# A change to a kernel

A Trainium2 kernel in raw Bass. Each change is traced through the code before it is run; then its result is given, and at the end why.

## The inputs

From the reference program:

~~~python
D_MODEL = 1024
BATCH = 1
SEQ = 256
DEPTH = 2
DEC_BATCH = 8
DEC_SEQ = 4
PAST_LEN = 1024
PAGE_SIZE = 128
N_A_LAYERS = DEPTH // 2
N_B_LAYERS = DEPTH - N_A_LAYERS
EPS = 1e-6
NEG = -1e30
CHUNK = 128
D_AV = 2 * D_MODEL
A_GROUPS = 8
A_GROUP_DIM = D_AV // A_GROUPS
HEAD_DIM = 64
WINDOWS = (128, 512, 2048)
DILATIONS = (1, 4, 16)
N_GROUPS_B = len(WINDOWS)
HPG = 4
N_HEADS_B = N_GROUPS_B * HPG
ATT_W = N_HEADS_B * HEAD_DIM
PEER_HEADS = 8
N_KEYS = 128
N_EXPERTS = N_KEYS * N_KEYS
D_QUERY = 256
D_HALF = D_QUERY // 2
PEER_TOPK = 16
PEER_BLOCK = 256
kernel_name = "yoco_gmlp_dilated_peer_step"
_drawn_inputs = setup_inputs
def setup_inputs(seed: int = 0) -> dict:
    key = jax.random.key(seed)
    ks = jax.random.split(key, 24)
    f32 = jnp.float32
    def nrm(k, shape, scale):
        return jax.random.normal(k, shape, f32) * scale
    def gain(k, shape):
        return 1.0 + 0.05 * jax.random.normal(k, shape, f32)
    lens = [min(w, PAST_LEN) for w in WINDOWS]
    return {
        'x_prompt': nrm(ks[0], (BATCH, SEQ, D_MODEL), 1.0),
        'x_sample': nrm(ks[1], (DEC_BATCH, DEC_SEQ, D_MODEL), 1.0),
        'cache_kv_w128': nrm(ks[2], (DEC_BATCH, lens[0], 2, HPG, HEAD_DIM), 1.0),
        'cache_kv_w512': nrm(ks[3], (DEC_BATCH, lens[1], 2, HPG, HEAD_DIM), 1.0),
        'cache_kv_w2048': nrm(ks[4], (DEC_BATCH, lens[2], 2, HPG, HEAD_DIM), 1.0),
        'a_norm': gain(ks[5], (N_A_LAYERS, D_MODEL)),
        'a_w_in': nrm(ks[6], (N_A_LAYERS, D_MODEL, 2 * D_AV), D_MODEL ** -0.5),
        'a_v_norm': gain(ks[7], (N_A_LAYERS, D_AV)),
        'a_w_s': nrm(ks[8], (N_A_LAYERS, A_GROUPS, CHUNK, CHUNK), 0.5 * CHUNK ** -0.5),
        'a_b_s': 1.0 + 0.1 * jax.random.normal(ks[9], (N_A_LAYERS, A_GROUPS, CHUNK), f32),
        'a_w_out': nrm(ks[10], (N_A_LAYERS, D_AV, D_MODEL), D_AV ** -0.5),
        'kv_norm': gain(ks[11], (D_MODEL,)),
        'w_kv': nrm(ks[12], (D_MODEL, 2 * ATT_W), D_MODEL ** -0.5),
        'b_norm': gain(ks[13], (N_B_LAYERS, D_MODEL)),
        'b_w_q': nrm(ks[14], (N_B_LAYERS, D_MODEL, ATT_W), D_MODEL ** -0.5),
        'b_w_o': nrm(ks[15], (N_B_LAYERS, ATT_W, D_MODEL), ATT_W ** -0.5),
        'ffn_norm': gain(ks[16], (DEPTH, D_MODEL)),
        'peer_w_q': nrm(ks[17], (DEPTH, D_MODEL, PEER_HEADS * D_QUERY), D_MODEL ** -0.5),
        'peer_sub_keys': nrm(ks[18], (DEPTH, 2, N_KEYS, D_HALF), D_HALF ** -0.5),
        'peer_u': nrm(ks[19], (DEPTH, N_EXPERTS, D_MODEL), D_MODEL ** -0.5),
        'peer_v': nrm(ks[20], (DEPTH, N_EXPERTS, D_MODEL), PEER_HEADS ** -0.5),
        'final_norm': gain(ks[21], (D_MODEL,)),
    }
def setup_inputs(seed=0):
    import zlib
    import numpy as np
    out = dict(_drawn_inputs(seed))
    spreads = {}
    factors = {'b_norm': 3.868}
    for name, (base, spread) in spreads.items():
        noise = np.random.default_rng([zlib.crc32(name.encode()), seed]).standard_normal(out[name].shape)
        drawn = base * np.exp(spread * noise) if base else spread * noise
        out[name] = __import__('jax').numpy.asarray(drawn.astype(out[name].dtype))
    for name, factor in factors.items():
        out[name] = (out[name] * factor).astype(out[name].dtype)
    return out
~~~

## The kernel

This version passes the check below. Parts that the changes do not touch are left out, as marked.

~~~python
from contextlib import ExitStack
import numpy as np
import concourse.bass as bass
from concourse import mybir
F32 = mybir.dt.float32
F16 = mybir.dt.float16
F32R = mybir.dt.float32r
U32 = mybir.dt.uint32
ACT = mybir.ActivationFunctionType
ALU = mybir.AluOpType
AXX = mybir.AxisListType.X
P = 128
D = 1024
DC = D // P
NPROMPT, NB, NS = 256, 8, 4
NSAMP = NB * NS
T = NPROMPT + NSAMP
TILES = [(0, 128), (128, 128), (256, 32)]
EPS = 1e-6
DAV = 2 * D
FC = DAV // P
AG = 8
# ... lines 23 to 26 left out
NK = 128
NQ = 4
EQ = NK // NQ
GT = 8
# ... lines 31 to 33 left out
WINDOWS_OF_GATES = [(0, 15), (3, 15), (0, 15), (0, 15)]
# ... lines 35 to 39 left out
NG, HPG, HD = 3, 4, 64
# ... lines 41 to 54 left out
NSC = SC_NEW + NG * NSAMP
TURNED = [1, 3, 7, 9, 10, 12, 13, 15]
SCOLS = sum(CK) + NG * NSAMP
BLK = 2048
R = 4
HBLK = BLK // 2
# ... lines 61 to 66 stand in the diff
          ("up", 3, None, (2, [], {h: [h] for h in range(8)})), ("down", 2, 3, None),
          ("down", 3, None, (3, [0, 1, 2], {0: [3], 1: [4, 5], 2: [6], 3: [7]}))]
BIG = -3.0e38
TO_ACT = [("v", 12), ("u", FC), ("s0", 9), ("U0", NK), ("kt", 4 * NB), ("s1", 9), ("U1", NK)]
TO_DVE = [("gate", FC), ("wo", DC), ("q0", HP), ("e0", 3), ("V0", NQ * DC),
          ("qb", AC), ("k", AC), ("sc", 2), ("ps", 24), ("ob", DC), ("q1", HP), ("e1", 3),
          ("V1", NQ * DC)]
MEAN_BANK = {1: 7, 2: 3, 3: 3, 4: 3, 5: 7}
def due(done, of, q):
    first, last = WINDOWS_OF_GATES[q]
    return min(GR, max(0, (16 * done - first * of) * GR // ((last - first) * of)))
def gated_after(q):
    out = {h: [] for h in range(EQ + 1)}
    for it in range(2):
# ... lines 81 to 87 left out
    at, out = 0, {}
# ... lines 89 to 92 left out
def build(nc, i, o):
    A0, D0 = starts(TO_ACT), starts(TO_DVE)
    with ExitStack() as ctx:
        def sem(name):
            return ctx.enter_context(nc.semaphore(name))
        cursor = {"at": (nc.sbuf_base + 31) // 32 * 32}
        def at_address(name, at, shape, dt=F32):
            return nc.alloc_sbuf_tensor_at(name, shape, dt, offset=at)
# ... lines 101 to 106 left out
        ring, ring_at = place("ring", [P, R, BLK])
        w_lo = at_address("w_lo", ring_at, [P, 2 * R, HBLK], F32R)
        wide, wide_at = place("wide", [P, 16 * T])
# ... lines 110 to 115 left out
        eh_hi = at_address("eh_hi", early_at, [P, DC, T], F32R)
        eh_lo = at_address("eh_lo", early_at + 4 * DC * T, [P, DC, T], F32R)
        ew_hi = at_address("ew_hi", early_at + 8 * DC * T, [P, HI_SLOTS, HBLK], F32R)
        C_lo = at_address("C_lo", big_at, [P, 2, EQ, T], F32R)
        stat, _ = place("stat", [P, 16])
# ... lines 121 to 129 left out
        hots, hots_at = place("hots", [P, 1664])
        work = at_address("work", hots_at, [P, 5632])
        C_hi, shared_at = place("C_hi", [P, EQ, T], F32R)
        cursor["at"] = hots_at + 4 * 5632
        hT, _ = place("hT", [P, DC, T])
# ... lines 135 to 138 left out
        cursor["at"] = max(cursor["at"], shared_at + 4 * EQ * T)
        assert cursor["at"] <= nc.sbuf_usable_end
        ps = ctx.enter_context(nc.psum_tensor("ps", [P, 8, 512], F32))
        def view(t, at, *shape, parts=P):
            n = int(np.prod(shape))
            v = t[0:parts, at:at + n]
            if len(shape) == 1:
                return v
            names = "abcd"[:len(shape)]
# ... lines 148 to 153 stand in the diff
        bss = view(big, DAV + AG * P, AG, NSAMP)
        wsp = view(big, 3328, AG, P)
        wss = view(big, 4352, AG, NSAMP)
        maskp = view(big, 4608, P)
        masks = view(big, 4736, NSAMP)
        iota = view(big, 15872, P)
# ... lines 160 to 162 left out
        S = view(big, EQ * T, HP, NK)
        cand = view(big, EQ * T + 2048, PH, TOP * TOP)
        eq = view(big, EQ * T + 4096, PH * TOP, TOP)
# ... lines 166 to 179 left out
        C = view(big, 0, 2, EQ, T)
# ... lines 181 to 194 left out
        PsN = view(wide, 4032, NG, NSAMP * HPG + 16)
# ... lines 196 to 203 left out
        gained_in_wide = squares_in_wide
        root_cols = warm[:, 5:8]
        hv = at_address("hv", hots_at, [P, DC, 2 * T], F32R)
        qn = slots[0:NSAMP].rearrange("p a b -> p (a b)")[:, 0:AW]
        landed = [sem(f"landed{r}") for r in range(R)]
        blocks_begun = sem("blocks_begun")
        x_loaded = [sem(f"x_loaded{k}") for k in range(NX)]
        consts_loaded, mix_loaded = sem("consts_loaded"), sem("mix_loaded")
        act_full, act_free = sem("act_full"), sem("act_free")
        dve_full, dve_free = sem("dve_full"), sem("dve_free")
        ones_set = sem("ones_set")
        x_ready = sem("x_ready")
# ... lines 216 to 221 stand in the diff
        hi_made, lo_made = sem("hi_made"), sem("lo_made")
        halves_begun = sem("halves_begun")
        ehi_made, elo_made, ehalves_begun = sem("ehi_made"), sem("elo_made"), sem("ehalves_begun")
        eh_hi_made, eh_lo_made = sem("eh_hi_made"), sem("eh_lo_made")
        h_hi_made, h_lo_made = sem("h_hi_made"), sem("h_lo_made")
        C_hi_made, C_lo_made = sem("C_hi_made"), sem("C_lo_made")
        sub_keys_loaded, sbias_loaded = sem("sub_keys_loaded"), sem("sbias_loaded")
        v_square, v_ready, ws_ready, ug_ready = sem("v_square"), sem("v_ready"), sem("ws_ready"), sem("ug_ready")
# ... lines 230 to 248 left out
        block = ctx.enter_context(nc.Block())
        @block.sync
        def _(sp):
# ... lines 252 to 255 left out
            for name in ("w_in_v", "w_in_u", "w_out", "peer_q0", "U0", "V0", "w_q", "w_k", "w_v",
# ... lines 257 to 260 left out
                if name.startswith("U"):
# ... lines 262 to 268 left out
                    for s, b0 in order:
                        with sp.Fori(0, per // R) as it:
                            for r in range(R):
                                sp.wait_ge(blocks_begun, it * R + (n + r - R + 2))
                                sp.dma_start(ring[:, r, :], s[it * R + (b0 + r)]).then_inc(landed[r], 16)
                        n += per
                    continue
                for b in range(src.shape[0]):
                    if n >= R:
                        sp.wait_ge(blocks_begun, n - R + 2)
                    sp.dma_start(ring[:, n % R, :], src[b]).then_inc(landed[n % R], 16)
                    n += 1
        @block.gpsimd
        def _(pool):
# ... lines 283 to 290 left out
            pool.dma_start(wsp, i["wsp"]).then_inc(mix_loaded, 16)
            pool.dma_start(wss[0:NSAMP], i["wss"]).then_inc(mix_loaded, 16)
            pool.dma_start(maskp, i["maskp"]).then_inc(mix_loaded, 16)
            pool.dma_start(masks[0:NSAMP], i["masks"]).then_inc(mix_loaded, 16)
            pool.wait_ge(v_ready, 1)
            pool.dma_start(o["a_v_prompt"], v[:, 1, :]).then_inc(av_saved, 16)
            pool.dma_start(o["a_v_sample"], v[0:NSAMP, 2, :]).then_inc(av_saved, 16)
# ... lines 298 to 309 left out
            pool.wait_ge(dve_free, D0["V0"] + 3 * DC)
# ... lines 311 to 321 left out
            pool.wait_ge(dve_free, D0["qb"] + AC)
            pool.memset(PsT[:, :, NSAMP * HPG:], 0.0).then_inc(pads_cleared, 1)
            pool.memset(PsN[:, :, NSAMP * HPG:], 0.0).then_inc(pads_cleared, 1)
            for b in range(NB):
                pool.wait_ge(act_free, A0["kt"] + 4 * (b + 1))
                load_cache(b, 1, vc_loaded)
            pool.wait_ge(dve_free, D0["k"] + AC)
# ... lines 329 to 331 left out
            pool.dma_start(o["v_sample"], av[0:NSAMP, 2, :]).then_inc(kv_saved, 16)
            for c in (0, DC // 2):
                pool.wait_ge(h_ready, 4 * DC + c + DC // 2)
                pool.dma_start(o["yT"][:, c:c + DC // 2, :], hT[:, c:c + DC // 2, :]).then_inc(out_done, 16)
# ... lines 336 to 339 left out
        def _(pe):
            state = {"block": 0, "half": 0}
            def arrived(n, i4=None, rounds=0):
                want = 16 * (n // R + 1)
                pe.wait_ge(landed[n % R], want if i4 is None else i4 * (16 * rounds) + want)
                return n % R
            def act_bank(stage, k):
                if k < 4:
                    if A0[stage] > 0:
                        pe.wait_ge(act_free, A0[stage])
                else:
                    pe.wait_ge(act_free, A0[stage] + k - 3)
                return k % 4
            def dve_bank(stage, k):
                if k < 4:
                    if D0[stage] > 0:
                        pe.wait_ge(dve_free, D0[stage])
                else:
                    pe.wait_ge(dve_free, D0[stage] + k - 3)
                return 4 + k % 4
            def mean_square(nth):
                if nth < 5:
                    pe.wait_ge(squares_added, nth)
                    pe.matmul(ps[:, MEAN_BANK[nth], 0:T], ones[:], rs[:, 1, :], start=True, stop=True).then_inc(mean_full, 1)
                    return
                src = hT
                for c in range(DC):
# ... lines 367 to 402 stand in the diff
                        pe.wait_ge(elo_made, e0 + h + 1 if it is None else it * 8 + (e0 + h + 1))
                        pe.wait_ge(dve_free, d0 + h - 3 if it is None else it * 8 + (d0 + h - 3))
                        for c in range(DC):
                            if it is None and h == 0:
                                pe.wait_ge(eh_lo_made, (layer + 1) * DC + c + 1)
                            at = slice(c * P, (c + 1) * P)
                            out = ps[:, 4 + h % 4, 0:T]
                            one = pe.matmul(out, ew_hi[:, h % HI_SLOTS, at], eh_hi[:, c, :], start=(c == 0), stop=False)
                            two = pe.matmul(out, ew_hi[:, h % HI_SLOTS, at], eh_lo[:, c, :], start=False, stop=False)
                            three = pe.matmul(out, w_lo[:, h % (2 * R), at], eh_hi[:, c, :],
                                              start=False, stop=(c == DC - 1))
                            if c == 0:
                                if h % 2 == 0:
                                    one.then_inc(blocks_begun, 1)
                                two.then_inc(ehalves_begun, 1)
                            if c == DC - 1:
                                three.then_inc(dve_full, 1)
                        if it is None and h == 1:
                            mean_square(2 + 2 * layer)
                eight(None)
# ... lines 423 to 431 left out
            for fg in range(4):
                if fg >= 2:
                    pe.wait_ge(act_free, 3 * (fg - 1))
                for hf in range(4):
                    n = 4 * fg + hf
                    pe.wait_ge(elo_made, n + 1)
                    for m, (t0, tn) in enumerate(TILES):
                        out = ps[0:tn, 3 * (fg % 2) + m, :]
                        for cc in range(2):
# ... lines 441 to 443 left out
                            at = slice(cc * 512, (cc + 1) * 512)
                            one = pe.matmul(out, value_weights(c, m, False), ew_hi[:, n % HI_SLOTS, at],
                                            start=(c == 0), stop=False)
                            two = pe.matmul(out, value_weights(c, m, False), w_lo[:, n % (2 * R), at],
                                            start=False, stop=False)
                            last = pe.matmul(out, value_weights(c, m, True), ew_hi[:, n % HI_SLOTS, at],
                                             start=False, stop=(c == DC - 1))
                            if m == 0 and cc == 0:
                                if n % 2 == 0:
                                    one.then_inc(blocks_begun, 1)
                                two.then_inc(ehalves_begun, 1)
                        if hf == 3:
                            last.then_inc(act_full, 1)
                    if n == 1:
                        mean_square(1)
                    if n == 3:
                        pe.wait_ge(root_made, 1)
                        for mm, (tt, tnn) in enumerate(TILES):
# ... lines 462 to 487 stand in the diff
                project_queries(layer)
                pe.wait_ge(dve_free, D0[f"q{layer}"] + HP)
                pe.wait_ge(sub_keys_loaded, 16 * (layer + 1))
                for m, (t0, tn) in enumerate(TILES):
                    for g4 in range(4):
                        if m < 2 or g4 == 0:
                            b = act_bank(f"s{layer}", 4 * m + g4)
                        rows = slice(0, P) if m < 2 else slice(32 * g4, 32 * g4 + tn)
                        for j in range(4):
                            hp = 4 * g4 + j
                            last = pe.matmul(ps[rows, b, j * NK:(j + 1) * NK], qT[:, hp, t0:t0 + tn],
                                             skT[:, layer, hp % 2, :], start=True, stop=True)
                        if m < 2 or g4 == 3:
                            last.then_inc(act_full, 1)
                def slot_transposes():
                    for m in range(3):
                        pe.wait_ge(slot_ready, layer + 1)
                        b = dve_bank(f"e{layer}", m)
# ... lines 506 to 513 left out
                        last.then_inc(dve_full, 1)
# ... lines 515 to 526 left out
                def up_whole(q):
                    n0 = state["block"]
                    k0 = A0[f"U{layer}"] + q * EQ
                    pe.wait_ge(act_free, A0[f"U{layer}"])
                    with pe.Fori(0, 2) as it:
                        for bl in range(8):
                            r = arrived(n0 + bl, it, 2)
                            for j in range(2 * bl, 2 * bl + 2):
                                pe.wait_ge(act_free, it * 16 + (k0 + j - 3))
                                for c in range(DC):
# ... lines 537 to 539 left out
                                    if c == 0 and j % 2 == 0:
                                        last.then_inc(blocks_begun, 1)
                                last.then_inc(act_full, 1)
                    state["block"] += EQ // 2
                def product(out, h, tile, hi, lo, start, stop):
                    at = slice(tile * P, (tile + 1) * P)
                    one = pe.matmul(out, w_hi[:, h % HI_SLOTS, at], hi, start=start, stop=False)
                    two = pe.matmul(out, w_hi[:, h % HI_SLOTS, at], lo, start=False, stop=False)
                    if tile == 0:
                        if h % 2 == 0:
                            one.then_inc(blocks_begun, 1)
                        two.then_inc(halves_begun, 1)
                    return pe.matmul(out, w_lo[:, h % (2 * R), at], hi, start=False, stop=stop)
                def up(q, gates=None):
                    h0 = state["half"]
                    k0 = A0[f"U{layer}"] + q * EQ
                    with pe.Fori(0, 2) as it:
                        for h in range(16):
                            pe.wait_ge(lo_made, it * 16 + (h0 + h + 1))
                            pe.wait_ge(act_free, it * 16 + (k0 + h - 3))
                            for c in range(DC):
                                last = product(ps[:, h % 4, 0:T], h, c, h_hi[:, c, :], h_lo[:, c, :],
                                               c == 0, c == DC - 1)
                                if c == DC - 1:
                                    last.then_inc(act_full, 1)
# ... lines 565 to 615 left out
            def key_products(b):
# ... lines 617 to 621 left out
                for g in (1, 2, 0):
                    n = CK[g] * CS[g]
                    for c in range(2):
                        dst = ps[c * 64:c * 64 + 64, 6, 0:512] if g == 1 else (
# ... lines 626 to 722 left out
            for fg in range(3):
                r = arrived(state["block"])
                for m, (t0, tn) in enumerate(TILES):
                    n = 3 * fg + m
                    if n < 2:
                        pe.wait_ge(act_free, A0["s1"])
                    else:
                        pe.wait_ge(values_free, n - 1)
                    for c in range(DC):
                        last = pe.matmul(ps[0:tn, n % 2, 0:256], hkv[:, c, t0:t0 + tn], ring[:, r, c * 256:(c + 1) * 256],
                                         start=(c == 0), stop=(c == DC - 1))
                        if m == 0 and c == 0:
                            last.then_inc(blocks_begun, 1)
# ... lines 736 to 786 left out
            for c in range(DC):
                b = dve_bank("ob", c)
                for f in range(AC):
                    k = c * AC + f
                    if k % 16 == 0:
                        r = arrived(state["block"])
                    last = pe.matmul(ps[:, b, 0:T], ring[:, r, (k % 16) * P:(k % 16 + 1) * P], hT[:, f, :],
                                     start=(f == 0), stop=(f == AC - 1))
                    if k % 16 == 0:
                        last.then_inc(blocks_begun, 1)
                        state["block"] += 1
# ... lines 798 to 804 stand in the diff
        def _(act):
            def full(stage, k):
                act.wait_ge(act_full, A0[stage] + k + 1)
                return k % 4
            def norm_part(nth, e0=None):
                if nth > 1:
                    act.wait_ge(x_ready, nth - 1)
                for k in range(NX):
                    if nth == 1:
                        act.wait_ge(x_loaded[k], 16)
                    piece = slice(k * DC // NX, (k + 1) * DC // NX)
                    dst = squares_in_wide if nth <= 2 else hT
                    act.activation(dst[:, piece, :], xT[:, piece, :], ACT.Square).then_inc(squares, 1)
                if e0 is not None:
                    early_upper(e0, HI_LEAD)
                act.activation(warm[:, nth - 1:nth], ones[:, 0:1], ACT.Sqrt)
                act.wait_ge(ms_ready, nth if nth == 1 else nth + 1)
                act.activation(rs[:, 1, :], rs[:, 0, :], ACT.Sqrt).then_inc(root_ready, 1)
            def early_upper(e0, k):
                bl = early_block[e0 // 16] + k // 2
                act.wait_ge(landed[bl % R], 16 * (bl // R + 1))
                if e0 + k >= HI_SLOTS:
# ... lines 827 to 838 stand in the diff
            act.wait_ge(ones_set, 1)
            for c in range(DC):
                act.wait_ge(gained, c + 1)
                act.activation(hv[:, c, 0:T], hT[:, c, :], ACT.Copy).then_inc(hv_hi_made, 1)
            for k in range(HI_LEAD):
                early_upper(0, k)
            norm_part(1, 0)
            for k in range(16):
                fg, hf = k // 4, k % 4
                if k:
                    early_upper((k + HI_LEAD) // 16 * 16, (k + HI_LEAD) % 16)
                if 6 <= k < 6 + DC:
                    early_h(k - 6)
                if hf == 3:
                    if fg == 0:
                        act.wait_ge(cols_ready, 1)
                    if fg == 3:
                        early_upper(16, HI_LEAD)
                    for m, (t0, tn) in enumerate(TILES):
                        act.wait_ge(act_full, 3 * fg + m + 1)
                        act.activation(v[0:tn, m, fg * 512:(fg + 1) * 512], ps[0:tn, 3 * (fg % 2) + m, :],
                                       ACT.Gelu_apprx_tanh, scale=root_cols[0:tn, m:m + 1]).then_inc(act_free, 1)
            act.wait_ge(act_free, A0["u"])
            act.wait_ge(moved, 1)
            for m, (t0, tn) in enumerate(TILES):
# ... lines 864 to 881 stand in the diff
                block0 = first_split_block[layer]
                def upper_part(k, it=None, per=16):
                    n = layer * SPLIT + k
                    bl = block0 + k // 2
                    want = 16 * (bl // R + 1)
                    act.wait_ge(landed[bl % R], want if it is None else it * (2 * per) + want)
                    if n >= HI_SLOTS or it is not None:
                        begun = n - HI_SLOTS + 2
                        act.wait_ge(halves_begun, begun if it is None else it * per + begun)
                    act.activation(w_hi[:, k % HI_SLOTS, :], ring[:, bl % R, (k % 2) * HBLK:(k % 2 + 1) * HBLK],
                                   ACT.Copy).then_inc(hi_made, 1)
                def gates_applied(q):
                    act.wait_ge(gate_free, (layer * NQ + q + 1) * NGG + CREDIT)
                    if q:
                        act.wait_ge(dve_full, D0[f"V{layer}"] + q * DC)
                def upper_C(q, pieces):
                    for e0, e1 in pieces:
                        act.activation(C_hi[:, e0:e1, :], C[:, q % 2, e0:e1, :], ACT.Copy).then_inc(C_hi_made, 1)
                def up(nth, q, split=None):
                    k0 = nth * EQ + HI_LEAD
                    u0 = A0[f"U{layer}"] + q * EQ
                    def step(h, it=None):
                        upper_part(k0 + h, it, 8)
                        act.wait_ge(act_full, u0 + h + 1 if it is None else it * 8 + (u0 + h + 1))
                        e = h if it is None else it * 8 + h
                        act.activation(C[:, q % 2, e, :], ps[:, h % 4, 0:T], ACT.Gelu_apprx_tanh).then_inc(act_free, 1)
# ... lines 908 to 935 left out
                for m in range(2):
                    for g4 in range(4):
                        b = full(f"s{layer}", 4 * m + g4)
                        act.activation(S2[:, m, g4 * 512:(g4 + 1) * 512], ps[:, b, :], ACT.Copy).then_inc(act_free, 1)
                b = full(f"s{layer}", 8)
                act.activation(Ssam.rearrange("p a b -> p (a b)"), ps[:, b, :], ACT.Copy).then_inc(act_free, 1)
                act.wait_ge(h_ready, (1 + 2 * layer) * DC + DC)
                act.activation(h_hi[:], hT[:], ACT.Copy).then_inc(h_hi_made, 1)
                k0 = A0[f"U{layer}"]
                with act.Fori(0, EQ // 8) as it:
                    for j in range(8):
                        act.wait_ge(act_full, it * 8 + (k0 + j + 1))
                        act.activation(C[:, 0, it * 8 + j, :], ps[:, j % 4, 0:T],
                                       ACT.Gelu_apprx_tanh).then_inc(act_free, 1)
# ... lines 950 to 1011 left out
            for n in range(9):
                fg, m = n // 3, n % 3
                tn = TILES[m][1]
# ... lines 1015 to 1019 left out
                if n:
                    u = n - 1
                    for half in range(u % 2 + 1):
                        b = turned_bank()
                        act.activation(PpT(u)[:, NG * half:NG * half + NG, :].rearrange("p a b -> p (a b)"),
                                       ps[:, b, 0:NG * P], ACT.Copy).then_inc(turned_free, 1)
# ... lines 1026 to 1031 left out
            for u in range(8):
# ... lines 1033 to 1035 left out
                dst = hT[row:row + HD, :, m * P:(m + 1) * P]
# ... lines 1037 to 1042 left out
        def _(dve):
# ... lines 1044 to 1047 left out
            def last_step():
                it = count["it"]
                dve.wait_ge(dstep, count["n"] if it is None else it * count["per"] + count["n"])
# ... lines 1051 to 1060 left out
            def full(stage, k):
                dve.wait_ge(dve_full, D0[stage] + k + 1)
# ... lines 1063 to 1067 left out
            def early_lower(e0, k):
                dve.wait_ge(ehi_made, e0 + k + 1)
                dve.tensor_tensor(w_lo[:, k % (2 * R), :], ring[:, k // 2 % R, k % 2 * HBLK:(k % 2 + 1) * HBLK],
                                  ew_hi[:, k % HI_SLOTS, :], ALU.subtract).then_inc(elo_made, 1)
            def norm(nth, e0=None):
# ... lines 1073 to 1078 left out
                if e0 is not None:
                    early_lower(e0, HI_LEAD)
                dve.wait_ge(mean_full, nth)
                dve.tensor_scalar(rs[:, 0, :], ps[:, MEAN_BANK[nth], 0:T], 1.0 / D, EPS, ALU.mult, ALU.add).then_inc(ms_ready, 1)
                dve.wait_ge(root_ready, nth if nth == 1 else nth + 1)
                link(dve.reciprocal(rs[:, 2, :], rs[:, 1, :]))
                if e0 is not None:
                    early_lower(e0, HI_LEAD + 1)
                newton(rs[:, 2, :], rs[:, 0, :], rs[:, 1, :])
            def early_lower_h(before, c, src=hT):
                dve.wait_ge(eh_hi_made, before + c + 1)
                dve.tensor_tensor(eh_lo[:, c, :], src[:, c, :], eh_hi[:, c, :], ALU.subtract).then_inc(eh_lo_made, 1)
            def scaled_chunk(gain, c, out=hT):
                dve.scalar_tensor_tensor(out=out[:, c, :], in0=xT[:, c, :], scalar=gains[:, gain, c:c + 1],
                                         in1=rs[:, 2, :], op0=ALU.mult, op1=ALU.mult).then_inc(h_ready, 1)
            def gained_chunk(gain, c, out):
# ... lines 1095 to 1110 stand in the diff
            def value_low(c):
                dve.wait_ge(hv_hi_made, c + 1)
                dve.tensor_tensor(hv[:, c, T + NSAMP:2 * T], hT[:, c, 0:NPROMPT], hv[:, c, 0:NPROMPT], ALU.subtract)
                dve.tensor_tensor(hv[:, c, T:T + NSAMP], hT[:, c, NPROMPT:T], hv[:, c, NPROMPT:T],
                                  ALU.subtract).then_inc(hv_lo_made, 1)
            for c in range(DC):
                if c % (DC // NX) == 0:
                    dve.wait_ge(x_loaded[c * NX // DC], 16)
                gained_chunk(0, c, hT)
# ... lines 1120 to 1123 left out
            for k in range(HI_LEAD):
                early_lower(0, k)
# ... lines 1126 to 1131 left out
            dve.tensor_copy(root_cols[0:NSAMP, 2:3], ps[0:NSAMP, 6, 2 * P:2 * P + 1]).then_inc(cols_ready, 1)
# ... lines 1133 to 1143 left out
            dve.tensor_tensor(wsp, wsp, maskp.unsqueeze(1).broadcast_to((P, AG, P)), ALU.mult)
            dve.tensor_tensor(wss[0:NSAMP], wss[0:NSAMP],
                              masks[0:NSAMP].unsqueeze(1).broadcast_to((NSAMP, AG, NSAMP)), ALU.mult).then_inc(ws_ready, 1)
            for k in range(HI_LEAD + 1):
                early_lower(16, k)
            dve.wait_ge(v_square, 1)
            dve.tensor_scalar(stat[:, 3:6], stat[:, 0:3], 1.0 / DAV, EPS, ALU.mult, ALU.add).then_inc(ms_ready, 1)
            early_lower(16, HI_LEAD + 1)
            dve.wait_ge(root_ready, 2)
            link(dve.reciprocal(stat[:, 9:12], stat[:, 6:9]))
            newton(stat[:, 9:12], stat[:, 3:6], stat[:, 12:15])
            for m, (t0, tn) in enumerate(TILES):
                last = dve.scalar_tensor_tensor(out=v[0:tn, m, :], in0=v[0:tn, m, :], scalar=stat[0:tn, 9 + m:10 + m],
                                                in1=vgain[0:tn], op0=ALU.mult, op1=ALU.mult)
# ... lines 1158 to 1169 stand in the diff
                link(dve.tensor_tensor(ps[:, b, NPROMPT:T], ps[:, b, NPROMPT:T], bss[:, g, :], ALU.add))
# ... lines 1171 to 1179 stand in the diff
                    dve.tensor_tensor(qT[:, c, :], ps[:, b, 0:T], rs[:, 2, :], ALU.mult).then_inc(dve_free, 1)
                    if 1 <= c < 16 - HI_LEAD - 1:
                        early_lower(e0, HI_LEAD + 1 + c)
                    if 4 <= c < 4 + DC:
                        scaled_chunk(1 if layer == 0 else 4, c - 4)
                def take_wait():
                    dve.memset(stat[:, 15:16], 0.0)
# ... lines 1187 to 1231 left out
                dve.wait_ge(act_free, A0[f"U{layer}"])
                route(2, Ssam, SH)
                dve.wait_ge(h_hi_made, layer + 1)
                dve.tensor_tensor(h_lo[:], hT[:], h_hi[:], ALU.subtract).then_inc(h_lo_made, 1)
# ... lines 1236 to 1248 left out
                def lower_part(n):
                    N = layer * SPLIT + n
                    dve.wait_ge(hi_made, N + 1)
                    dve.tensor_tensor(w_lo[:, n % (2 * R), :], ring[:, n // 2 % R, n % 2 * HBLK:(n % 2 + 1) * HBLK],
                                      w_hi[:, n % HI_SLOTS, :], ALU.subtract).then_inc(lo_made, 1)
# ... lines 1254 to 1285 left out
                def apply_gates(q, j):
                    dve.wait_ge(gate_full, (layer * NQ + q) * NGG + j + 1)
                    dst = C[:, q % 2, :, j * GT:(j + 1) * GT]
# ... lines 1289 to 1293 left out
                def lower_C(q, chunks):
                    for k in chunks:
                        e0, e1 = CCHUNKS[k]
# ... lines 1297 to 1303 left out
                for nth, (kind, q, gates, lows) in enumerate(STAGES):
# ... lines 1305 to 1312 left out
                    for h in range(EQ):
# ... lines 1314 to 1320 left out
                        if kind == "down" and h % 4 == 3:
                            add_output(q, h // 4)
                            if layer == 0 and q == NQ - 1:
                                dve.wait_ge(dve_free, D0["V0"] + q * DC + h // 4 + 1)
# ... lines 1325 to 1328 left out
                dve.wait_ge(dve_free, D0[f"V{layer}"] + NQ * DC)
# ... lines 1330 to 1339 left out
            for n in range(AC):
                dve.wait_ge(dve_full, D0["k"] + n + 1)
                dve.tensor_copy(ak[:, n, :], ps[:, 4 + n % 2, 0:T]).then_inc(dve_free, 1)
            dve.wait_ge(sbias_loaded, 16)
            dve.wait_ge(dve_full, D0["sc"] + 2)
# ... lines 1345 to 1356 left out
            dve.wait_ge(dve_free, D0["ps"])
            link(dve.reduce_max(stat[:, 9:10], Ss, AXX))
            dve.tensor_scalar(stat[:, 9:10], stat[:, 9:10], -1.0, None, ALU.mult).then_inc(sm_in, 1)
            dve.wait_ge(dist_loaded, 16)
            def unit_scores(u):
# ... lines 1362 to 1365 left out
                dve.wait_ge(dve_full, D0["ps"] + 3 * u + 3)
# ... lines 1367 to 1370 left out
                dve.wait_ge(dve_free, D0["ps"] + 3 * u + 3)
# ... lines 1372 to 1376 left out
            link(dve.reciprocal(stat[:, 10:11], stat[:, 10:11]))
            dve.tensor_scalar(Ss, Ss, stat[:, 10:11], None, ALU.mult).then_inc(sm_out, 1)
            for u in range(8):
# ... lines 1380 to 1382 left out
                total = stat[:, 12 + 2 * m:13 + 2 * m]
# ... lines 1384 to 1387 left out
            for n in range(2 * NG):
                half, g = n // NG, n % NG
                for pr in range(2):
                    turned = ps[:, (2, 3, 7)[n // 2], n % 2 * 256 + pr * P:n % 2 * 256 + (pr + 1) * P].rearrange(
                        "p (b r) -> p b r", b=4)
                    for j in range(2):
                        rows, at = slice(j * HD, (j + 1) * HD), NS * (2 * pr + j)
                        last = dve.tensor_copy(
                            hT[rows, 2 * g + pr, NPROMPT + 16 * half:NPROMPT + 16 * half + 16].rearrange(
# ... lines 1397 to 1403 stand in the diff
                scaled_chunk(5, c)
def _lhs_blocks(w):
    m = w.shape[1] // 256
    return w.reshape(8, 128, m, 2, 128).transpose(2, 1, 3, 0, 4).reshape(m, 128, 2048)
def _constants():
# ... lines 1409 to 1413 left out
    for g, (w, d) in enumerate(zip(WINDOWS, DILS)):
# ... lines 1415 to 1434 left out
def _layout(a):
# ... lines 1436 to 1446 left out
    i["wss"] = np.tile(ws[:, :4, :4].transpose(2, 0, 1), (8, 1, 8))
# ... lines 1448 to 1484 left out
~~~

## The check

Each version is built for the chip and then run in the instruction-level simulator with its race detector on. The run must end, and the outputs must be finite and agree with the reference within bounds. A version can fail by a data race, a semaphore race, a deadlock, NaN or inf, wrong values, a read of memory that it has not written, or a refusal by the build. The simulator fills memory that was never written with NaN and refuses most reads of bytes that still belong to an earlier tile.

## Change 1, to the kernel above

~~~diff
--- before.py
+++ after.py
@@ -61,6 +61,7 @@
 HI_SLOTS = 4
 HI_LEAD, LO_LEAD = 3, 2
 SPLIT = 7 * EQ
+GATE_LAG = 7
 CCHUNKS = [(0, 1), (1, 3), (3, 6), (6, 10), (10, 14), (14, 19), (19, 25), (25, 32)]
 STAGES = [("up", 1, 0, None), ("down", 0, 1, (0, [0, 1, 2], {0: [3], 1: [4, 5], 2: [6], 3: [7]})),
           ("up", 2, None, (1, [], {h: [h] for h in range(8)})), ("down", 1, 2, None),
@@ -148,6 +149,8 @@
             return v.rearrange(f"p ({' '.join(names)}) -> p {' '.join(names)}",
                                **{c: s for c, s in zip(names, shape)})
         uT = view(wide, 0, FC, T)
+        ug_hi = at_address("ug_hi", hots_at, [P, FC, T], F32R)
+        ug_lo = at_address("ug_lo", wide_at, [P, FC, T], F32R)
         v = view(mid, 0, 3, DAV)
         vgain = view(big, 0, DAV)
         bsp = view(big, DAV, AG, P)
@@ -216,6 +219,7 @@
         squares = sem("squares")
         ms_ready, root_ready = sem("ms_ready"), sem("root_ready")
         h_ready, gained = sem("h_ready"), sem("gained")
+        ug_hi_made, ug_lo_made = sem("ug_hi_made"), sem("ug_lo_made")
         hv_hi_made, hv_lo_made = sem("hv_hi_made"), sem("hv_lo_made")
         mean_full, squares_added = sem("mean_full"), sem("squares_added")
         root_made, root_turned, cols_ready = sem("root_made"), sem("root_turned"), sem("cols_ready")
@@ -367,36 +371,43 @@
                     pe.wait_ge(squares, (nth - 1) * NX + c * NX // DC + 1)
                     last = pe.matmul(ps[:, MEAN_BANK[nth], 0:T], ones[:], src[:, c, :], start=(c == 0), stop=(c == DC - 1))
                 last.then_inc(mean_full, 1)
-            def project_split(stage, e0, fresh):
-                def eight(it):
-                    for h in range(8):
-                        pe.wait_ge(elo_made, e0 + h + 1 if it is None else it * 8 + (e0 + h + 1))
-                        if it is None and h < 4:
-                            pe.wait_ge(act_free, A0[stage] - 3 if h < 3 else A0[stage] - 2)
-                        else:
-                            free = A0[stage] + h - 3
-                            pe.wait_ge(act_free, free if it is None else it * 8 + free)
-                        for c in range(DC):
-                            if it is None and h == 0:
-                                pe.wait_ge(eh_lo_made, fresh + c + 1)
-                            at = slice(c * P, (c + 1) * P)
-                            out = ps[:, h % 4, 0:T]
-                            one = pe.matmul(out, ew_hi[:, h % HI_SLOTS, at], eh_hi[:, c, :], start=(c == 0), stop=False)
-                            two = pe.matmul(out, ew_hi[:, h % HI_SLOTS, at], eh_lo[:, c, :], start=False, stop=False)
-                            three = pe.matmul(out, w_lo[:, h % (2 * R), at], eh_hi[:, c, :],
-                                              start=False, stop=(c == DC - 1))
-                            if c == 0:
-                                if h % 2 == 0:
-                                    one.then_inc(blocks_begun, 1)
-                                two.then_inc(ehalves_begun, 1)
-                            if c == DC - 1:
-                                three.then_inc(act_full, 1)
-                eight(None)
-                with pe.Fori(1, 2) as it:
-                    eight(it)
+            def mixer_gate(c):
+                b = dve_bank("gate", c)
+                g = c * P // 256
+                for m, (t0, tn) in enumerate(TILES):
+                    w = wsp[:, g, :] if m < 2 else wss[0:NSAMP, g, :]
+                    last = pe.matmul(ps[:, b, t0:t0 + tn], v[0:tn, m, c * P:(c + 1) * P], w, start=True, stop=True)
+                last.then_inc(dve_full, 1)
+            def mixer_u():
+                for h in range(16):
+                    pe.wait_ge(elo_made, 16 + h + 1)
+                    if h < 4:
+                        pe.wait_ge(act_free, A0["u"] - 3 if h < 3 else A0["u"] - 2)
+                    else:
+                        pe.wait_ge(act_free, A0["u"] + h - 3)
+                    for c in range(DC):
+                        if h == 0:
+                            pe.wait_ge(eh_lo_made, c + 1)
+                        at = slice(c * P, (c + 1) * P)
+                        out = ps[:, h % 4, 0:T]
+                        one = pe.matmul(out, ew_hi[:, h % HI_SLOTS, at], eh_hi[:, c, :], start=(c == 0), stop=False)
+                        two = pe.matmul(out, ew_hi[:, h % HI_SLOTS, at], eh_lo[:, c, :], start=False, stop=False)
+                        three = pe.matmul(out, w_lo[:, h % (2 * R), at], eh_hi[:, c, :],
+                                          start=False, stop=(c == DC - 1))
+                        if c == 0:
+                            if h % 2 == 0:
+                                one.then_inc(blocks_begun, 1)
+                            two.then_inc(ehalves_begun, 1)
+                    three.then_inc(act_full, 1)
+                    if h == GATE_LAG:
+                        pe.wait_ge(v_ready, 1)
+                        pe.wait_ge(ws_ready, 1)
+                        pe.wait_ge(act_free, A0["u"])
+                    if h >= GATE_LAG:
+                        mixer_gate(h - GATE_LAG)
                 state["block"] += 8
             def project_queries(layer):
-                e0, d0 = 16 * (layer + 2), D0[f"q{layer}"]
+                e0, d0 = 16 * (layer + 3), D0[f"q{layer}"]
                 pe.wait_ge(act_free, A0[f"s{layer}"])
                 def eight(it):
                     for h in range(8):
@@ -462,26 +473,26 @@
                             last = pe.transpose(ps[0:tnn, 6, mm * P:(mm + 1) * P], rs[:, 2, tt:tt + tnn], ident[:])
                         last.then_inc(root_turned, 1)
             state["block"] += 8
-            project_split("u", 16, 0)
-            pe.wait_ge(v_ready, 1)
-            pe.wait_ge(ws_ready, 1)
-            for c in range(FC):
-                b = dve_bank("gate", c)
-                g = c * P // 256
-                for m, (t0, tn) in enumerate(TILES):
-                    w = wsp[:, g, :] if m < 2 else wss[0:NSAMP, g, :]
-                    last = pe.matmul(ps[:, b, t0:t0 + tn], v[0:tn, m, c * P:(c + 1) * P], w, start=True, stop=True)
-                last.then_inc(dve_full, 1)
+            mixer_u()
+            for c in range(16 - GATE_LAG, FC):
+                mixer_gate(c)
             for c in range(DC):
-                r = arrived(state["block"])
                 b = dve_bank("wo", c)
-                for f in range(FC):
-                    if c == 0:
-                        pe.wait_ge(ug_ready, f + 1)
-                    last = pe.matmul(ps[:, b, 0:T], ring[:, r, f * P:(f + 1) * P], uT[:, f, :],
-                                     start=(f == 0), stop=(f == FC - 1))
-                    if f == 0:
-                        last.then_inc(blocks_begun, 1)
+                for n in range(2 * c, 2 * c + 2):
+                    pe.wait_ge(elo_made, 32 + n + 1)
+                    for k in range(8):
+                        f = n % 2 * 8 + k
+                        if c == 0:
+                            pe.wait_ge(ug_lo_made, f + 1)
+                        at = slice(k * P, (k + 1) * P)
+                        out = ps[:, b, 0:T]
+                        one = pe.matmul(out, ew_hi[:, n % HI_SLOTS, at], ug_hi[:, f, :], start=(f == 0), stop=False)
+                        two = pe.matmul(out, ew_hi[:, n % HI_SLOTS, at], ug_lo[:, f, :], start=False, stop=False)
+                        last = pe.matmul(out, w_lo[:, n % (2 * R), at], ug_hi[:, f, :], start=False, stop=(f == FC - 1))
+                        if k == 0:
+                            if n % 2 == 0:
+                                one.then_inc(blocks_begun, 1)
+                            two.then_inc(ehalves_begun, 1)
                 last.then_inc(dve_full, 1)
                 state["block"] += 1
             def peer(layer):
@@ -798,7 +809,7 @@
                 last.then_inc(dve_full, 1)
             peer(1)
             mean_square(5)
-        early_block = [0, 8, 8 + 8 + DC, 8 + 8 + DC + 8 + 8 * EQ // 2 + 12]
+        early_block = [0, 8, 8 + 8, 8 + 8 + DC, 8 + 8 + DC + 8 + 8 * EQ // 2 + 12]
         first_split_block = [8 + 8 + DC + 8 + EQ // 2]
         first_split_block.append(first_split_block[0] + SPLIT // 2 + 3 + 3 + 3 + 3 + 8 + EQ // 2)
         @block.scalar
@@ -827,12 +838,6 @@
                     act.wait_ge(ehalves_begun, e0 + k - HI_SLOTS + 2)
                 act.activation(ew_hi[:, k % HI_SLOTS, :], ring[:, bl % R, (k % 2) * HBLK:(k % 2 + 1) * HBLK],
                                ACT.Copy).then_inc(ehi_made, 1)
-            def early_outputs(stage, e0, dst, function, first=0, last=16):
-                for c in range(first, last):
-                    if HI_LEAD < c + HI_LEAD < 16:
-                        early_upper(e0, c + HI_LEAD)
-                    act.wait_ge(act_full, A0[stage] + c + 1)
-                    act.activation(dst[:, c, :], ps[:, c % 4, 0:T], function).then_inc(act_free, 1)
             def early_h(c):
                 act.wait_ge(h_ready, c + 1)
                 act.activation(eh_hi[:, c, :], hT[:, c, :], ACT.Copy).then_inc(eh_hi_made, 1)
@@ -864,18 +869,33 @@
                 junk = work[0:tn, m * DAV:(m + 1) * DAV] if m < 2 else view(big, 16384, DAV, parts=tn)
                 last = act.activation(junk, v[0:tn, m, :], ACT.Square, accum_out=stat[0:tn, m:m + 1])
             last.then_inc(v_square, 1)
-            early_outputs("u", 16, uT, ACT.Gelu_apprx_tanh, 0, 2)
-            act.wait_ge(ms_ready, 2)
-            act.activation(stat[:, 6:9], stat[:, 3:6], ACT.Sqrt).then_inc(root_ready, 1)
-            early_outputs("u", 16, uT, ACT.Gelu_apprx_tanh, 2)
+            def gated_high(c):
+                act.wait_ge(ug_ready, c + 1)
+                act.activation(ug_hi[:, c, :], uT[:, c, :], ACT.Copy).then_inc(ug_hi_made, 1)
+            for c in range(FC):
+                if c == 2:
+                    act.wait_ge(ms_ready, 2)
+                    act.activation(stat[:, 6:9], stat[:, 3:6], ACT.Sqrt).then_inc(root_ready, 1)
+                if c:
+                    early_upper((16 + c + HI_LEAD) // 16 * 16, (c + HI_LEAD) % 16)
+                act.wait_ge(act_full, A0["u"] + c + 1)
+                act.activation(uT[:, c, :], ps[:, c % 4, 0:T], ACT.Gelu_apprx_tanh).then_inc(act_free, 1)
+                if c > GATE_LAG:
+                    gated_high(c - GATE_LAG - 1)
+            for c in range(FC - GATE_LAG - 1, FC):
+                gated_high(c)
+            early_upper(32, HI_LEAD)
             def peer(layer):
-                e0 = 16 * (layer + 2)
+                e0 = 16 * (layer + 3)
                 src = hT if layer == 0 else gained_in_wide
                 for c in range(DC):
+                    if layer == 0:
+                        for k in range(4 + 2 * c, min(6 + 2 * c, 16)):
+                            early_upper(32, k)
                     act.wait_ge(gained, (1 + 2 * layer) * DC + c + 1)
                     act.activation(eh_hi[:, c, :], src[:, c, :], ACT.Copy).then_inc(eh_hi_made, 1)
-                    if 4 <= c < 4 + HI_LEAD:
-                        early_upper(e0, c - 4)
+                    if DC - HI_LEAD <= c:
+                        early_upper(e0, c - (DC - HI_LEAD))
                 norm_part(2 + 2 * layer, e0)
                 for k in range(HI_LEAD + 1, 16):
                     early_upper(e0, k)
@@ -1095,16 +1115,20 @@
                 dve.tensor_scalar(out[:, c, :], xT[:, c, :], gains[:, gain, c:c + 1], None, ALU.mult).then_inc(gained, 1)
             def add_chunks(stage, gain, before, out, e0):
                 for c in range(DC):
+                    if stage == "wo":
+                        for k in range(4 + 2 * c, min(6 + 2 * c, 16)):
+                            early_lower(32, k)
                     b = full(stage, c)
                     dve.tensor_tensor(xT[:, c, :], xT[:, c, :], ps[:, b, 0:T], ALU.add).then_inc(dve_free, 1)
                     if c:
                         early_lower_h(before, c - 1, out)
                     dve.wait_ge(dve_free, D0[stage] + c + 1)
                     gained_chunk(gain, c, out)
-                    if DC - 1 - HI_LEAD <= c < DC - 1:
-                        early_lower(e0, c - (DC - 1 - HI_LEAD))
+                    if DC - HI_LEAD <= c < DC - 1:
+                        early_lower(e0, c - (DC - HI_LEAD))
                 dve.engine_nop().then_inc(x_ready, 1)
                 early_lower_h(before, DC - 1, out)
+                early_lower(e0, HI_LEAD - 1)
             dve.memset(stat[:], 1.0).then_inc(moved, 1)
             dve.engine_nop().then_inc(gate_free, CREDIT)
             dve.wait_ge(consts_loaded, 16 * 3)
@@ -1158,12 +1182,10 @@
                 if m == 2:
                     last.then_inc(v_ready, 1)
                 early_lower(16, HI_LEAD + 2 + m)
-            for k in range(HI_LEAD + 5, 16):
-                early_lower(16, k)
-            dve.wait_ge(act_free, A0["s0"])
-            for c in range(FC):
+            def gated(c):
                 b = full("gate", c)
                 g = c * P // 256
+                dve.wait_ge(act_free, A0["u"] + c + 1)
                 dve.tensor_tensor(ps[:, b, 0:NPROMPT].rearrange("p (m t) -> p m t", m=2),
                                   ps[:, b, 0:NPROMPT].rearrange("p (m t) -> p m t", m=2),
                                   bsp[:, g:g + 1, :].broadcast_to((P, 2, P)), ALU.add)
@@ -1171,9 +1193,24 @@
                 dve.tensor_tensor(uT[:, c, :], uT[:, c, :], ps[:, b, 0:T], ALU.mult).then_inc(dve_free, 1)
                 dve.wait_ge(dve_free, D0["gate"] + c + 1)
                 dve.engine_nop().then_inc(ug_ready, 1)
-            add_chunks("wo", 1, DC, hT, 32)
+            def gated_low(c):
+                dve.wait_ge(ug_hi_made, c + 1)
+                dve.tensor_tensor(ug_lo[:, c, :], uT[:, c, :], ug_hi[:, c, :], ALU.subtract).then_inc(ug_lo_made, 1)
+            for k in range(HI_LEAD + 5, 16):
+                early_lower(16, k)
+                gated(k - HI_LEAD - 5)
+            for c in range(16 - HI_LEAD - 5, FC):
+                early = c - (16 - HI_LEAD - 5)
+                if early < HI_LEAD:
+                    early_lower(32, early)
+                gated(c)
+                gated_low(early)
+            for c in range(8, FC):
+                gated_low(c)
+            early_lower(32, HI_LEAD)
+            add_chunks("wo", 1, DC, hT, 48)
             def peer(layer):
-                e0 = 16 * (layer + 2)
+                e0 = 16 * (layer + 3)
                 norm(2 + 2 * layer, e0)
                 for c in range(HP):
                     b = full(f"q{layer}", c)
@@ -1397,7 +1434,7 @@
                                 "p (b t) -> p b t", b=4), turned[rows, :, at:at + NS])
             last.then_inc(samples_out, 1)
             dve.wait_ge(kv_saved, 16 * 3)
-            add_chunks("ob", 4, 2 * DC, gained_in_wide, 48)
+            add_chunks("ob", 4, 2 * DC, gained_in_wide, 64)
             peer(1)
             norm(5)
             for c in range(DC):
~~~

### Trace

**Step 1. The diff in order.**
- `GATE_LAG = 7` is new.
- `ug_hi` is placed at `hots_at` and `ug_lo` at `wide_at`, both [P, 16, 288] F32R. Semaphores `ug_hi_made` and `ug_lo_made` are new.
- PE: `project_split` becomes `mixer_gate` and `mixer_u`. The gates (banks 4-7) start after u half 7 (banks 0-3). `project_queries` moves to base 16*(layer+3).
- PE: `wo` becomes 16 split halves with bases 32..47.
- `early_block` gains one entry, 16.
- ACT: u outputs, `gated_high`, and upper halves for 32 and for 48/64.
- DVE: `add_chunks`, `gated`, `gated_low`, and bases 48 and 64.

**Step 2. Space and aliases.** `ug_hi` takes 16*288*4 = 18432 bytes. `work` owns 5632*4 = 22528 bytes at the same address, and `hT` is placed after those. Is anything live there? `hv`, also 18432 bytes, was read by the value matmuls. ACT reaches `gated_high(0)` only after `act.wait_ge(act_full, 3 * fg + m + 1)` with value 12, so those reads are complete. The square junk in `work` was written by ACT itself. `act.wait_ge(ms_ready, 2)` at c=2 follows DVE's `wait_ge(v_square, 1)`, so those writes have completed too. Lines 298 to 309 of the pool queue are left out, and any write there into `hots` cannot be judged.

**Step 3. `ug_lo` over `uT`.** Both are [P, 16, 288] of 4 bytes at the start of `wide`, so chunk c of one is exactly chunk c of the other. Can the subtraction overwrite `uT[c]` before ACT has copied it? `dve.wait_ge(ug_hi_made, c + 1)` stands before it, and the subtraction is elementwise in place. ACT's copy waits on `ug_ready`, whose nop follows `dve.wait_ge(dve_free, D0["gate"] + c + 1)`, so the product has landed. PE waits on `ug_lo_made` f+1 for c == 0. That covers both operands, because lo follows hi. The next writer of `wide`, the squares of norm 2, waits on `x_ready` 1. That comes after the last `full("wo", 7)`.

**Step 4. PSUM banks when gates start inside u.** Gate 0 takes bank 4 with no `dve_free` wait, because D0["gate"] = 0. Value group fg=3 used banks 3, 4 and 5. `pe.wait_ge(act_free, A0["u"])`, value 12, means all were read. Bank 6 was read before `cols_ready`, which ACT awaits before its first value output. Bank 7 (mean 1) was read by DVE before `ms_ready` 1, which lies behind the root. Gate 4 waits for `dve_free` 1. `wo` chunk 0 waits for 16. The u outputs remain in banks 0-3, so the two streams never share a bank.

**Step 5. Is there a cycle in the u phase?** DVE has lowered 16+0..7 by the end of the v scaling, with `v_ready` incremented before 16+7.
- PE h=7 needs elo 24, then emits gate 0.
- DVE k=8 needs ehi 25, which is ACT c=5's `early_upper(16, 8)`. That waits for ehalves 22, meaning h=5 has begun. `gated(0)` then runs.
- ACT c=8 does upper 11 (ehalves 25, h=8 begun, elo 25 present), gelu 8, then `gated_high(0)` on `ug_ready` 1. DVE's path to that value needs nothing past ACT c=5.
- Middle, k=12: lower 12 comes from ACT c=9, and gate 4 follows h=11, which needs `act_free` u+8.
- Last, k=15: lower 15 comes from ACT c=12, which has passed `gated_high(3)`, supplied at k=11. Gate 7 follows h=14.
The chain always leads back to earlier trips.

**Step 6. Handover to w_out.** ACT c=13, 14, 15 give (16+c+3)//16*16 = 32 with k = 0, 1, 2. They wait for ehalves 30, 31, 32: u halves 13, 14, 15 begun. DVE c=8..10 lowers these, runs `gated(8..10)`, then `gated_low(0..2)`. `gated_high(8)` needs `ug_ready` 9, given by `gated(8)` before any later low. `early_upper(32, 3)` needs ehalves 33. Does PE's half 0 depend on half 3? It needs elo 33, `dve_free` 16 and `ug_lo_made` 1, all given before DVE's `early_lower(32, 3)`. No cycle.

**Step 7. The wo loop.** At c, ACT's uppers 4+2c and 5+2c need halves 2c+1 and 2c+2 begun. PE's half 2c+2 needs elo 32+2c+3. DVE has lowered through 2c+3 by trip c-1 (through 3 before c=0).
- c=0: uppers 4 and 5 need ehalves 34 and 35. PE half 2 has bank 5 free and elo 35.
- c=3: half 8 uses bank 4 again and needs `dve_free` D0["wo"]+1, given at c=0.
- c=5: upper 15 needs half 12; its bank 6 needs chunk 2 added. Upper(48,0) then needs ehalves 46, half 13, whose lower was made at c=4.
- c=7: upper(48,2) needs half 15, lowered at c=5.
DVE lowers 48+0 at c=5, 48+1 at c=6, and 48+2 after the loop. `norm` makes 3 and 4, and the queries 5..15. Each number is made once.

**Step 8. Ring and slots.** `w_lo` lies on the ring, so k%8 must match the block's slot. The bases are 0, 8, 16, 24 and 24+8+128+12 = 172, all multiples of 4. Block 16 is w_out's first, and `state["block"]` is 16 there. Half n holds f = n%2*8+k, matching the old `ring[:, r, f*P...]`. Could a DMA overwrite a block being read? Block n waits for begun n-2, so block n-4 is finished, and PE's use required both the hi and lo conversions. Overwriting `ew_hi` slot n%4 requires half n-3 begun, hence n-4 complete. TensorE matmuls complete in program order, as the Trainium skill's TensorE page says, so this counter is sound.

**Step 9. Values, counts and operands.** Each chunk has 16 f tiles times hi*hi, hi*lo and lo*hi; start is at f=0 and stop at f=15, one group in one 288-column bank. Only the lo*lo term is dropped, as in the other split products. `eh_lo_made` is 8 from u, then `before` = DC gives 9..16, matching (layer+1)*DC+c+1. `gated` also waits for `act_free` u+c+1, replacing the removed s0 wait. Layer 1 uses base 64 and block 172, where the former list pointed. ACT and DVE only touch SBUF or PSUM in legal 4-byte types.

**Step 10. Weighing.** No cycle, stale slot or miscount turned up. The riskiest new access is `ug_lo` written over `uT`, closed by `dve.wait_ge(ug_hi_made, c + 1)`. What remains is the unseen pool lines and the unseen placement of `early_at`; `ew_hi` is already live beside `v` and `wsp` during u. The forecast is a pass.

Verdict before the run: it passes the check (chance of passing: 84 in 100).

### Result

The version passed the check. It also gave the right result on a Trainium2 chip.

## Why change 1 passed

A near version read memory that it had not written, or went out of bounds:

~~~text
RuntimeError: Attempt to read data for sbuf tensor w_lo_51 (id: 8) accessed memory that's potentially conflicting with
  - ring_50 (line 101, 
~~~

From that version to this one:

~~~diff
--- before.py
+++ after.py
@@ -895,6 +895,6 @@
                     act.wait_ge(gained, (1 + 2 * layer) * DC + c + 1)
                     act.activation(eh_hi[:, c, :], src[:, c, :], ACT.Copy).then_inc(eh_hi_made, 1)
-                    if 4 <= c < 4 + HI_LEAD:
-                        early_upper(e0, c - 4)
+                    if DC - HI_LEAD <= c:
+                        early_upper(e0, c - (DC - HI_LEAD))
                 norm_part(2 + 2 * layer, e0)
                 for k in range(HI_LEAD + 1, 16):
@@ -1125,8 +1125,9 @@
                     dve.wait_ge(dve_free, D0[stage] + c + 1)
                     gained_chunk(gain, c, out)
-                    if DC - 1 - HI_LEAD <= c < DC - 1:
-                        early_lower(e0, c - (DC - 1 - HI_LEAD))
+                    if DC - HI_LEAD <= c < DC - 1:
+                        early_lower(e0, c - (DC - HI_LEAD))
                 dve.engine_nop().then_inc(x_ready, 1)
                 early_lower_h(before, DC - 1, out)
+                early_lower(e0, HI_LEAD - 1)
             dve.memset(stat[:], 1.0).then_inc(moved, 1)
             dve.engine_nop().then_inc(gate_free, CREDIT)
~~~

`ehi_made` and `elo_made` only count increments, so the code requires halves to be made in the order they are numbered. The delicate place is the handover from the w_out halves to the query halves in the `wo` loop.

In this version, trip c=5 makes w_out halves 14 and 15 first. Only then does `if DC - HI_LEAD <= c:` admit `early_upper(48, 0)`. DVE keeps the same order: 14, 15, then `early_lower(48, 0)`, with half 2 after the loop.

The near version's `if 4 <= c < 4 + HI_LEAD` and `DC - 1 - HI_LEAD <= c` admitted query half 0 at c=4, when only w_out halves up to 13 had been made. `early_lower(48, 0)` waits for `ehi_made` 49. ACT reaches that with 46 increments, the early one, and uppers 14 and 15. The early lower then raises `elo_made` from 46 to 47. PE's half 14 waits for exactly 32 + 14 + 1 = 47 and reads `w_lo[:, 6]`, which aliases the first half of ring slot 3. Its lower part was not yet written there, so the bytes still belonged to the ring's DMA.

The message names `w_lo` against `ring`; that half 14 is the failing read is likely, not printed. On DVE, `early_lower(32, 14)` was not exposed: it followed `early_lower(48, 0)`, whose wait for 49 already covers uppers 14 and 15.

The trace in hindsight. Step 7 decided it: at c=5 it places upper 15 before upper(48,0), and it puts 48+0, 48+1 and 48+2 at c=5, c=6 and after the loop. Recounted, its values hold, among them ehalves 46 for half 13. It said "Each number is made once", but did not state that the counters also need the halves in order, which is what the near version broke. Step 10 named `ug_lo` over `uT` as the riskiest access instead; that access is indeed closed by `ug_hi_made`. Steps 2 and 10 left open the unseen pool lines and the placement of `early_at`; the simulator pass found no conflict there, and the separate chip run gave the right result.

To carry over. When one counting semaphore spans two successive streams of weight halves and a change lengthens the first, list the increments in issue order on both producers and check that no half of the second stream is counted before the last half of the first.
